# Expert slot capacity lowered from 128 to 110, with the slot-number constants changed to match

A Trainium2 kernel in raw Bass, reviewed for correctness before it was run.

## The reference

~~~python
import jax, jax.numpy as jnp
from jax import lax
import numpy as np
D_MODEL = 1024
BATCH = 1
SEQ = 256
DEPTH = 2
DEC_BATCH = 8
DEC_SEQ = 8
PAST_LEN = 1024
PAGE_SIZE = 128
N_A_LAYERS = DEPTH // 2
N_B_LAYERS = DEPTH - N_A_LAYERS
N_DENSE = (DEPTH + 1) // 2
N_MOE = DEPTH // 2
CHUNK = 128
N_GROUPS = 8
D_GATE = 2 * D_MODEL
N_HEADS = 8
Q_RANK = 3 * D_MODEL // 8
KV_RANK = D_MODEL // 4
D_NOPE = 128
D_ROPE = 64
D_V = 128
QBLOCK = 128
ROPE_THETA = 10000.0
D_FF = 2816
N_EXPERTS = 8
TOP_K = 2
EPS = 1e-6
ATTN_SCALE = (D_NOPE + D_ROPE) ** -0.5
kernel_name = 'yoco_chunk_gmlp_mla_moe_step'
def rmsnorm(x, g):
    xf = x.astype(jnp.float32)
    y = xf * lax.rsqrt(jnp.mean(xf * xf, axis=-1, keepdims=True) + EPS)
    return (y * g.astype(jnp.float32)).astype(x.dtype)
def rope(x, pos):
    half = D_ROPE // 2
    inv = ROPE_THETA ** (-jnp.arange(half, dtype=jnp.float32) / half)
    ang = pos.astype(jnp.float32)[:, None] * inv[None, :]
    shape = (ang.shape[0],) + (1,) * (x.ndim - 3) + (half,)
    cos = jnp.cos(ang).reshape(shape)
    sin = jnp.sin(ang).reshape(shape)
    xf = x.astype(jnp.float32)
    x1, x2 = xf[..., :half], xf[..., half:]
    return jnp.concatenate([x1 * cos - x2 * sin, x1 * sin + x2 * cos], axis=-1).astype(x.dtype)
def chunk_gmlp(x, norm_g, w_in, b_in, sgu_g, w_s, b_s, w_out, b_out):
    bsz, s, _ = x.shape
    L = min(s, CHUNK)
    h = rmsnorm(x, norm_g)
    z = jax.nn.gelu(h @ w_in + b_in)
    u, v = z[..., :D_GATE], z[..., D_GATE:]
    v = rmsnorm(v, sgu_g)
    vg = v.reshape(bsz, s // L, L, N_GROUPS, D_GATE // N_GROUPS)
    w = w_s[:, :L, :L] * jnp.tril(jnp.ones((L, L), w_s.dtype))
    mix = jnp.einsum('gij,bnjgc->bnigc', w, vg) + b_s[:, :L].T[None, None, :, :, None]
    out = (u * mix.reshape(bsz, s, D_GATE)) @ w_out + b_out
    return out, v
def dense_swiglu(h, wg, wu, wd):
    return (jax.nn.silu(h @ wg) * (h @ wu)) @ wd
def moe_swiglu(h, w_router, wg, wu, wd):
    shp = h.shape
    t = h.reshape(-1, D_MODEL)
    probs = jax.nn.softmax((t @ w_router).astype(jnp.float32), axis=-1)
    top_p, top_i = lax.top_k(probs, TOP_K)
    top_p = top_p / jnp.sum(top_p, axis=-1, keepdims=True)
    gates = jnp.sum(jax.nn.one_hot(top_i, N_EXPERTS, dtype=jnp.float32) * top_p[..., None], axis=-2)
    gates = gates.astype(h.dtype)
    def expert(acc, xs):
        wg_e, wu_e, wd_e, g_e = xs
        y = (jax.nn.silu(t @ wg_e) * (t @ wu_e)) @ wd_e
        return acc + g_e[:, None] * y, None
    out, _ = lax.scan(expert, jnp.zeros_like(t), (wg, wu, wd, gates.T))
    return out.reshape(shp)
def channel_mixer(x, layer, p):
    h = rmsnorm(x, p['f_norm_g'][layer])
    i = layer // 2
    if layer % 2 == 0:
        return dense_swiglu(h, p['d_w_gate'][i], p['d_w_up'][i], p['d_w_down'][i])
    return moe_swiglu(h, p['m_w_router'][i], p['m_w_gate'][i], p['m_w_up'][i], p['m_w_down'][i])
def shared_key_side(x, pos, kv_norm_g, w_dkv, kv_lat_g, w_kr, kr_g):
    h = rmsnorm(x, kv_norm_g)
    c = rmsnorm(h @ w_dkv, kv_lat_g)
    kr = rope(rmsnorm(h @ w_kr, kr_g), pos)
    return c, kr
def key_rms_scale(c, w_uk):
    k = jnp.einsum('tr,rhd->thd', c, w_uk).astype(jnp.float32)
    return lax.rsqrt(jnp.mean(k * k, axis=-1) + EPS)
def mla_attend_block(q_abs, q_rope, qpos, c, kr, r, kpos):
    s = (jnp.einsum('bqhr,bkr->bhqk', q_abs, c).astype(jnp.float32) * jnp.swapaxes(r, 1, 2)[:, :, None, :]
         + jnp.einsum('bqhd,bkd->bhqk', q_rope, kr).astype(jnp.float32))
    s = jnp.where(kpos[None, :] <= qpos[:, None], s * ATTN_SCALE, -jnp.inf)
    prob = jax.nn.softmax(s, axis=-1).astype(c.dtype)
    return jnp.einsum('bhqk,bkr->bqhr', prob, c)
def mla_attend(q_abs, q_rope, qpos, c, kr, r, kpos):
    bsz, q_len = q_abs.shape[:2]
    L = min(q_len, QBLOCK)
    nb = q_len // L
    def split(a):
        return jnp.swapaxes(a.reshape((bsz, nb, L) + a.shape[2:]), 0, 1)
    o = lax.map(lambda blk: mla_attend_block(blk[0], blk[1], blk[2], c, kr, r, kpos),
                (split(q_abs), split(q_rope), qpos.reshape(nb, L)))
    return jnp.swapaxes(o, 0, 1).reshape(bsz, q_len, N_HEADS, KV_RANK)
def mla_mixer(x, pos, c, kr, r, kpos, norm_g, w_dq, q_lat_g, w_uq, qn_g, qr_g, w_o, kn_g, w_uk, w_uv):
    bsz, s, _ = x.shape
    h = rmsnorm(x, norm_g)
    cq = rmsnorm(h @ w_dq, q_lat_g)
    q = jnp.einsum('bsr,rhd->bshd', cq, w_uq)
    qn = rmsnorm(q[..., :D_NOPE], qn_g)
    qr = rope(rmsnorm(q[..., D_NOPE:], qr_g), pos)
    q_abs = jnp.einsum('bshd,rhd->bshr', qn * kn_g, w_uk)
    o_lat = mla_attend(q_abs, qr, pos, c, kr, r, kpos)
    o = jnp.einsum('bshr,rhd->bshd', o_lat, w_uv)
    return o.reshape(bsz, s, N_HEADS * D_V) @ w_o
def trunk(x, pos, past_c, past_kr, p):
    v_rows = []
    c_new = kr_new = c_all = kr_all = r_all = kpos = None
    for layer in range(DEPTH):
        if layer < N_A_LAYERS:
            a = layer
            out, v = chunk_gmlp(x, p['a_norm_g'][a], p['a_w_in'][a], p['a_b_in'][a], p['a_sgu_g'][a],
                                p['a_w_s'][a], p['a_b_s'][a], p['a_w_out'][a], p['a_b_out'][a])
            x = x + out
            v_rows.append(v)
        else:
            if layer == N_A_LAYERS:
                c_new, kr_new = shared_key_side(x, pos, p['kv_norm_g'], p['w_dkv'], p['kv_lat_g'],
                                                p['w_kr'], p['kr_g'])
                if past_c is None:
                    c_all, kr_all, kpos = c_new, kr_new, pos
                else:
                    c_all = jnp.concatenate([past_c, c_new], axis=1)
                    kr_all = jnp.concatenate([past_kr, kr_new], axis=1)
                    kpos = jnp.arange(c_all.shape[1], dtype=jnp.int32)
                w_uk = p['w_uk']
                r_all = lax.map(lambda cb: key_rms_scale(cb, w_uk), c_all)
            b = layer - N_A_LAYERS
            x = x + mla_mixer(x, pos, c_all, kr_all, r_all, kpos, p['b_norm_g'][b], p['b_w_dq'][b],
                              p['b_q_lat_g'][b], p['b_w_uq'][b], p['b_qn_g'][b], p['b_qr_g'][b],
                              p['b_w_o'][b], p['kn_g'], p['w_uk'], p['w_uv'])
        x = x + channel_mixer(x, layer, p)
    return x, c_new, kr_new, jnp.stack(v_rows)
def setup_inputs(seed: int = 0) -> dict:
    key = jax.random.key(seed)
    ks = jax.random.split(key, 40)
    f32 = jnp.float32
    def nrm(k, shape, scale):
        return scale * jax.random.normal(k, shape, f32)
    def gain(k, shape):
        return 1.0 + 0.05 * jax.random.normal(k, shape, f32)
    n_pages = PAST_LEN // PAGE_SIZE
    n_pool = (5 * DEC_BATCH * n_pages) // 4
    perm = jax.random.permutation(ks[4], n_pool)[: DEC_BATCH * n_pages]
    page_table = perm.reshape(DEC_BATCH, n_pages).astype(jnp.int32)
    na, nb = N_A_LAYERS, N_B_LAYERS
    return {
        'x_prompt': nrm(ks[0], (BATCH, SEQ, D_MODEL), 1.0),
        'x_sample': nrm(ks[1], (DEC_BATCH, DEC_SEQ, D_MODEL), 1.0),
        'cache_latent': nrm(ks[2], (n_pool, PAGE_SIZE, KV_RANK), 1.0),
        'cache_krope': nrm(ks[3], (n_pool, PAGE_SIZE, D_ROPE), 1.0),
        'page_table': page_table,
        'a_norm_g': gain(ks[5], (na, D_MODEL)),
        'a_w_in': nrm(ks[6], (na, D_MODEL, 2 * D_GATE), D_MODEL ** -0.5),
        'a_b_in': nrm(ks[7], (na, 2 * D_GATE), 0.02),
        'a_sgu_g': gain(ks[8], (na, D_GATE)),
        'a_w_s': nrm(ks[9], (na, N_GROUPS, CHUNK, CHUNK), CHUNK ** -0.5),
        'a_b_s': 1.0 + nrm(ks[10], (na, N_GROUPS, CHUNK), 0.02),
        'a_w_out': nrm(ks[11], (na, D_GATE, D_MODEL), D_GATE ** -0.5),
        'a_b_out': nrm(ks[12], (na, D_MODEL), 0.02),
        'kv_norm_g': gain(ks[13], (D_MODEL,)),
        'w_dkv': nrm(ks[14], (D_MODEL, KV_RANK), D_MODEL ** -0.5),
        'kv_lat_g': gain(ks[15], (KV_RANK,)),
        'w_kr': nrm(ks[16], (D_MODEL, D_ROPE), D_MODEL ** -0.5),
        'kr_g': gain(ks[17], (D_ROPE,)),
        'kn_g': gain(ks[18], (D_NOPE,)),
        'w_uk': nrm(ks[19], (KV_RANK, N_HEADS, D_NOPE), KV_RANK ** -0.5),
        'w_uv': nrm(ks[20], (KV_RANK, N_HEADS, D_V), KV_RANK ** -0.5),
        'b_norm_g': gain(ks[21], (nb, D_MODEL)),
        'b_w_dq': nrm(ks[22], (nb, D_MODEL, Q_RANK), D_MODEL ** -0.5),
        'b_q_lat_g': gain(ks[23], (nb, Q_RANK)),
        'b_w_uq': nrm(ks[24], (nb, Q_RANK, N_HEADS, D_NOPE + D_ROPE), Q_RANK ** -0.5),
        'b_qn_g': gain(ks[25], (nb, D_NOPE)),
        'b_qr_g': gain(ks[26], (nb, D_ROPE)),
        'b_w_o': nrm(ks[27], (nb, N_HEADS * D_V, D_MODEL), (N_HEADS * D_V) ** -0.5),
        'f_norm_g': gain(ks[28], (DEPTH, D_MODEL)),
        'd_w_gate': nrm(ks[29], (N_DENSE, D_MODEL, D_FF), D_MODEL ** -0.5),
        'd_w_up': nrm(ks[30], (N_DENSE, D_MODEL, D_FF), D_MODEL ** -0.5),
        'd_w_down': nrm(ks[31], (N_DENSE, D_FF, D_MODEL), D_FF ** -0.5),
        'm_w_router': nrm(ks[32], (N_MOE, D_MODEL, N_EXPERTS), D_MODEL ** -0.5),
        'm_w_gate': nrm(ks[33], (N_MOE, N_EXPERTS, D_MODEL, D_FF), D_MODEL ** -0.5),
        'm_w_up': nrm(ks[34], (N_MOE, N_EXPERTS, D_MODEL, D_FF), D_MODEL ** -0.5),
        'm_w_down': nrm(ks[35], (N_MOE, N_EXPERTS, D_FF, D_MODEL), D_FF ** -0.5),
    }
def reference(x_prompt, x_sample, cache_latent, cache_krope, page_table,
              a_norm_g, a_w_in, a_b_in, a_sgu_g, a_w_s, a_b_s, a_w_out, a_b_out,
              kv_norm_g, w_dkv, kv_lat_g, w_kr, kr_g, kn_g, w_uk, w_uv,
              b_norm_g, b_w_dq, b_q_lat_g, b_w_uq, b_qn_g, b_qr_g, b_w_o,
              f_norm_g, d_w_gate, d_w_up, d_w_down, m_w_router, m_w_gate, m_w_up, m_w_down):
    p = {
        'a_norm_g': a_norm_g, 'a_w_in': a_w_in, 'a_b_in': a_b_in, 'a_sgu_g': a_sgu_g,
        'a_w_s': a_w_s, 'a_b_s': a_b_s, 'a_w_out': a_w_out, 'a_b_out': a_b_out,
        'kv_norm_g': kv_norm_g, 'w_dkv': w_dkv, 'kv_lat_g': kv_lat_g, 'w_kr': w_kr, 'kr_g': kr_g,
        'kn_g': kn_g, 'w_uk': w_uk, 'w_uv': w_uv,
        'b_norm_g': b_norm_g, 'b_w_dq': b_w_dq, 'b_q_lat_g': b_q_lat_g, 'b_w_uq': b_w_uq,
        'b_qn_g': b_qn_g, 'b_qr_g': b_qr_g, 'b_w_o': b_w_o,
        'f_norm_g': f_norm_g, 'd_w_gate': d_w_gate, 'd_w_up': d_w_up, 'd_w_down': d_w_down,
        'm_w_router': m_w_router, 'm_w_gate': m_w_gate, 'm_w_up': m_w_up, 'm_w_down': m_w_down,
    }
    pos_p = jnp.arange(x_prompt.shape[1], dtype=jnp.int32)
    y_p, lat_p, kr_p, _ = trunk(x_prompt, pos_p, None, None, p)
    n_seq, n_pages = page_table.shape
    past_len = n_pages * cache_latent.shape[1]
    past_c = cache_latent[page_table].reshape(n_seq, past_len, KV_RANK)
    past_kr = cache_krope[page_table].reshape(n_seq, past_len, D_ROPE)
    pos_s = past_len + jnp.arange(x_sample.shape[1], dtype=jnp.int32)
    y_s, lat_s, kr_s, v_s = trunk(x_sample, pos_s, past_c, past_kr, p)
    return (y_p, y_s, lat_p, kr_p, lat_s, kr_s, v_s)
_drawn_inputs = setup_inputs
def setup_inputs(seed=0):
    import zlib
    import numpy as np
    out = dict(_drawn_inputs(seed))
    spreads = {}
    factors = {'kn_g': 6.11, 'b_qn_g': 6.305, 'b_qr_g': 6.229}
    for name, (base, spread) in spreads.items():
        noise = np.random.default_rng([zlib.crc32(name.encode()), seed]).standard_normal(out[name].shape)
        drawn = base * np.exp(spread * noise) if base else spread * noise
        out[name] = __import__('jax').numpy.asarray(drawn.astype(out[name].dtype))
    for name, factor in factors.items():
        out[name] = (out[name] * factor).astype(out[name].dtype)
    return out
~~~

## The kernel before

This version passed the check below.

Parts that the change does not touch are left out, as marked.

~~~python
import concourse.bass as bass
from concourse import mybir
from contextlib import ExitStack
P = 128
D_MODEL, SEQ, DEC_BATCH, DEC_SEQ = 1024, 256, 8, 8
PAST_LEN, PAGE = 1024, 128
D_GATE, N_GROUPS, N_HEADS = 2048, 8, 8
Q_RANK, KV_RANK, D_NOPE, D_ROPE = 384, 256, 128, 64
D_FF, N_EXPERTS = 2816, 8
EPS = 1e-6
ATTN_SCALE = (D_NOPE + D_ROPE) ** -0.5
MASKED = -1e30
NT = 3
ROWS = [128, 128, DEC_BATCH * DEC_SEQ]
NTOK = sum(ROWS)
NSMP = ROWS[2]
KC = D_MODEL // P
N_PAGES = PAST_LEN // PAGE
FF_CH = D_FF // P
FF_BL = FF_CH // 2
NKEYS = PAST_LEN + NSMP
CAP = 128
MAX_EXTRA = 4
NITEM = N_EXPERTS + MAX_EXTRA
C_ID, C_TRIU, C_CAUS, C_BLK, C_REP, C_NEWM, C_IOTA = 0, 128, 256, 384, 448, 512, 1024
C_VALID, C_PRI, C_EIDX, C_COS, C_SIN = 1152, 1155, 1163, 1179, 1275
C_END = 1371
G_A, G_BU, G_F0, G_KV, G_B, G_QL, G_QN, G_KN, G_F1 = 0, 8, 24, 32, 40, 48, 51, 52, 53
G_END = 61
def tok(t):
    return slice(t * P, t * P + ROWS[t])
def yoco_step(nc, xp, xs_in, c_lat, c_kr, ptab, consts, cols, b_v, sgu_g, w_in, wsT, b_s, w_out, b_out,
              kv_lat_g, kr_g, qr_g, w_ckr, w_uk, w_ukT, w_uv, w_dq, w_uq, w_o, w_router,
              d_gu, d_down, m_gu, m_down, y_p, y_s, lat_p, kr_p, lat_s, kr_s, v_s):
    f32, i32 = mybir.dt.float32, mybir.dt.int32
    ALU, ACT, AX = mybir.AluOpType, mybir.ActivationFunctionType, mybir.AxisListType.X
    MUL, ADD, SUB = ALU.mult, ALU.add, ALU.subtract
    ctx = ExitStack()
    with ctx:
        def sb(name, shape, dt=f32):
            return ctx.enter_context(nc.sbuf_tensor(name, shape, dt))
        def sem(name):
            return ctx.enter_context(nc.semaphore(name))
        X = sb("X", [P, NT, D_MODEL])
        WSLOT, NW = 4096, 5
        W = sb("W", [P, NW * WSLOT])
        K = sb("K", [P, C_END])
        G = sb("G", [P, G_END])
        brow = sb("brow", [P, KV_RANK + 2 * D_ROPE])
        pages_i = sb("pages_i", [1, DEC_BATCH * N_PAGES], i32)
        st = sb("st", [P, 128])
        rs_m, rs_t = sb("rs_m", [P, 64]), sb("rs_t", [P, 64])
        ARENA = 107 * 256
        arena = sb("arena", [P, ARENA])
        def area(kb, *shape):
            at, n = int(kb * 256), 1
            for s in shape:
                n *= s
            assert at + n <= ARENA
            v = arena[:, at:at + n]
            if len(shape) == 2:
                return v.rearrange("p (a b) -> p a b", a=shape[0])
            if len(shape) == 3:
                return v.rearrange("p (a b c) -> p a b c", a=shape[0], b=shape[1])
            if len(shape) == 4:
                return v.rearrange("p (a b c d) -> p a b c d", a=shape[0], b=shape[1], c=shape[2])
            return v
        ident, triu, causal = K[:, C_ID:C_ID + P], K[:, C_TRIU:C_TRIU + P], K[:, C_CAUS:C_CAUS + P]
        iota = K[:, C_IOTA:C_IOTA + P]
        XS = area(60.5, NT, D_MODEL)
        hT = area(72.5, KC, NTOK)
        hbT = area(82.5, KC, NTOK)
        V = area(0, NT, D_GATE)
        uT = area(24, 16, NTOK)
        bv_bc = area(44, D_GATE)
        sgu_bc = area(52, D_GATE)
        vjunk = area(60.5, D_GATE)
        bs_raw = area(102.5, N_GROUPS, P)
        bs_bc = area(82.5, N_GROUPS, NTOK)
        ws = area(92.5, N_GROUPS, P)
        bout_bc = area(96.5, D_MODEL)
        ws_new = area(100.5, N_GROUPS, DEC_BATCH, DEC_SEQ)
        gtmp = area(102.5, 2, NTOK)
        wrep = area(105, N_GROUPS, DEC_SEQ)
        ffT = area(0, FF_CH, NTOK)
        sg = area(28, 2, NTOK)
        wuk = area(0, 2, N_HEADS * D_NOPE)
        wuv = area(8, 2, N_HEADS * P)
        Cn = area(16, NT, KV_RANK)
        KRn = area(19, NT, D_ROPE)
        cTn = area(20, 2, NTOK)
        krTn = area(22.5, NTOK)
        qrP = area(24, N_HEADS, SEQ)
        qrS = area(32, DEC_BATCH, N_HEADS, DEC_SEQ)
        qnT = area(34, N_HEADS, NTOK)
        wukT = area(44, N_HEADS, KV_RANK)
        cqs = area(52, NT, Q_RANK)
        cqT = area(56.5, 3, NTOK)
        Q = area(60.5, NT, N_HEADS, D_NOPE + D_ROPE)
        QR = area(78.5, NT, N_HEADS, D_ROPE)
        qjunk = area(84.5, N_HEADS, D_NOPE + D_ROPE)
        kjunk = area(102.5, N_HEADS, D_NOPE)
        krtmp = area(92.5, NT, D_ROPE)
        rope1, rope2 = area(94.5, N_HEADS, 32), area(95.5, N_HEADS, 32)
        krope1, krope2 = area(93.5, NT, 32), area(94, NT, 32)
        qaP = area(60.5, 2, N_HEADS, SEQ)
        Rb = area(76.5, N_HEADS, SEQ)
        qaS = area(88.5, DEC_BATCH, 2, N_HEADS * DEC_SEQ)
        OLTp = area(34, 2, N_HEADS, SEQ)
        sP = area(52, 2, SEQ)
        PTp = area(54, 2, 2, P)
        cT = area(34, 2, PAST_LEN)
        krT = area(42.25, PAST_LEN)
        S = area(46.35, NKEYS)
        stmp = area(52, NKEYS)
        Rs = area(56.25, NKEYS)
        RsN = area(23.75, NSMP)
        qab = area(25, 2, N_HEADS * DEC_SEQ)
        qrb = area(26, N_HEADS * DEC_SEQ)
        oT = area(60.5, N_HEADS, NTOK)
        sksb = area(74.5, N_PAGES, N_HEADS * DEC_SEQ)
        rnb = area(58, N_HEADS * DEC_SEQ)
        OLTs = area(70.5, DEC_BATCH, 2, N_HEADS, DEC_SEQ)
        Cpg = [area(92.5, N_PAGES, KV_RANK), area(76.5, N_PAGES, KV_RANK)]
        KRpg = [area(100.5, N_PAGES, D_ROPE), area(102.5, N_PAGES, D_ROPE)]
        PT = area(104.5, 9, N_HEADS * DEC_SEQ)
        sjunk = area(84.5, N_HEADS, D_NOPE)
        Sel = area(24, NT, P)
        SelT = area(26, NTOK)
        xgT = area(28, KC, P)
        gsil = area(32, 2, 256)
        hmul = area(34, 2, 256)
        hmT = area(36, 2, 2, P)
        yg = area(38, D_MODEL)
        gt = area(42, 24, 24)
        item_pos = area(45, NITEM, NT)
        item_gate = area(45.5, NITEM, NT)
        posc = area(46, NT)
        gatec = area(46.1, NT)
        gslot = area(46.2, 1)
        ones = area(50, P)
        wr = area(47, KC, N_EXPERTS)
        xtab = area(48, 8, 48)
        cnt_i = sb("cnt_i", [1, 1 + MAX_EXTRA], i32)
        SS, RSTD, SSV, RSV = 0, 4, 8, 12
        SCK, RCK = 16, 24
        SQL, RQL = 32, 36
        SKN = 40
        SQN, SQR = 64, 88
        PMX, PNM, PSUM_, PRC = 112, 114, 116, 118
        SMX, SNM, SSUM, SRC = 120, 121, 122, 123
        sks = sb("sks", [P, N_PAGES, N_HEADS])
        bank = [ctx.enter_context(nc.psum_tensor(f"bank{i}", [P, 512], f32)) for i in range(8)]
        s_const, s_x, s_rows, s_gm, s_mla, s_wr, s_pt = (sem(n) for n in (
            "const_loaded", "x_loaded", "rows_loaded", "gmlp_rows_loaded", "mla_weights_loaded",
            "router_loaded", "page_table_loaded"))
        w_ready = [sem(f"w_ready{i}") for i in range(NW)]
        w_used = sem("w_used")
        s_out, y_out = sem("keys_written"), sem("y_written")
        rnb_done = sem("new_key_rstd")
        s_zero = sem("zeroed")
        v_out = sem("v_rows_written")
        chain = sem("vector_chain")
        achain = sem("scalar_chain")
        x_ready = [sem(f"x_ready{i}") for i in range(5)]
        nsq = [sem(f"norm_squares{i}") for i in range(4)]
        nxs = [sem(f"norm_scaled{i}") for i in range(4)]
        ntr = [sem(f"norm_transposed{i}") for i in range(4)]
        nht = [sem(f"norm_evacuated{i}") for i in range(4)]
        (v_mm, v_biased, v_gelu, v_sq, v_norm, u_mm, u_done, rep_mm, ws_done, mix_mm, gu_done, gout_mm,
         g_mm, silu_done, up_mm, ff_done, dout_mm) = (sem(n) for n in (
             "v_mm", "v_biased", "v_gelu", "v_squares", "v_normed", "u_mm", "u_gelu", "ws_replicated",
             "ws_ready", "mix_mm", "gated", "gmlp_out_mm", "gate_mm", "silu_done", "up_mm", "ff_done",
             "dense_out_mm"))
        (ckr_mm, ckr_sq, c_new, kr_new, dq_mm, dq_sq, cq_scaled, cq_tr, cqT_done, ck_tr, ckT_done, kn_mm,
         kn_sq, kn_red, q_mm, q_copied, q_sq, q_scaled, qn_tr, qr_tr, qnT_done, qrT_done, qa_mm, qa_act, qa_dve,
         rb_mm, rb_done) = (sem(n) for n in (
             "ckr_mm", "ckr_squares", "c_new", "kr_new", "dq_mm", "dq_squares", "cq_scaled",
             "cq_transposed", "cqT_done", "ck_transposed", "ckT_done", "new_key_mm", "new_key_squares",
             "new_key_reduced", "q_mm", "q_copied", "q_squares", "q_scaled", "qn_transposed", "qr_transposed",
             "qnT_done", "qrT_done", "qabs_mm", "qabs_act", "qabs_dve", "r_spread", "r_copied"))
        (ps_mm, ps_max, ps_exp, ps_prob, pp_tr, pp_done, po_mm, po_done, oTp_mm, oTp_done, oTs_mm, oTs_done,
         wo_mm) = (sem(n) for n in (
             "p_scores_mm", "p_max", "p_exp", "p_prob", "p_prob_tr", "p_probT", "p_out_mm", "p_out",
             "oT_prompt_mm", "oT_prompt", "oT_sample_mm", "oT_sample", "wo_mm"))
        pg_ready = [sem("pages_ready0"), sem("pages_ready1")]
        (q_picked, pg_tr, pg_ev, kk_mm, kk_sq, kk_red, kk_rstd, sa_mm, sb_mm, sb_ev, rr_tr, rr_ev, ss_a, ss_done,
         se_exp, se_prob, st_tr, st_done, so_mm, so_done) = (sem(n) for n in (
             "query_picked", "page_transposed", "page_evacuated", "key_mm", "key_squares", "key_reduced",
             "key_rstd", "score_c_mm", "score_r_mm", "score_r_copied", "r_transposed", "r_evacuated",
             "score_c_read", "scores_max", "s_exp", "s_prob", "s_prob_tr", "s_probT", "s_out_mm", "s_out"))
        (lg_mm, lg_max, lg_exp, mask_done, cum_mm, table_done) = (sem(n) for n in (
            "logits_mm", "logits_max", "logits_exp", "routed", "ranks_mm", "tables_done"))
        gu_ready = [sem(f"expert_gu_ready{i}") for i in range(4)]
        dn_ready = [sem(f"expert_down_ready{i}") for i in range(2)]
        (gu_used, dn_used, e_silu, e_h, e_tr, e_trd, sel_done, ga_mm, ga_done, selT_mm, selT_done, y_mm, y_done,
         sc_mm, sc_done) = (sem(n) for n in (
             "expert_gu_mm", "expert_down_used", "expert_silu", "expert_h", "expert_h_tr", "expert_hT",
             "selection_done", "gather_mm", "gathered", "selT_mm", "selT_done", "expert_y_mm",
             "expert_y_gated", "scatter_mm", "scattered"))
        def rows_of(w, a, b):
            return w[a * P:b * P, :].rearrange("(k p) n -> p k n", p=P)
        items = []
        for n in list(range(4, 8)) + list(range(4)):
            items.append((rows_of(w_in, 0, KC)[:, :, n * 512:(n + 1) * 512], KC, 512))
        IT_OUT = len(items)
        items += [(rows_of(w_out, 4 * n, 4 * n + 4), 4, D_MODEL) for n in range(4)]
        IT_GU = len(items)
        items += [(d_gu[n], KC, 512) for n in range(FF_BL)]
        IT_DN = len(items)
        items += [(rows_of(d_down, 4 * n, min(4 * n + 4, FF_CH)), min(4, FF_CH - 4 * n), D_MODEL) for n in range(6)]
        IT_CK = len(items)
        items.append((rows_of(w_ckr, 0, KC), KC, KV_RANK + D_ROPE))
        IT_DQ = len(items)
        items.append((rows_of(w_dq, 0, KC), KC, Q_RANK))
        IT_UQ = len(items)
        items += [(rows_of(w_uq, 0, 3)[:, :, n * 768:(n + 1) * 768], 3, 768) for n in range(2)]
        IT_WO = len(items)
        items += [(rows_of(w_o, 4 * n, 4 * n + 4), 4, D_MODEL) for n in range(2)]
        def weights(n):
            _, k, c = items[n]
            return W[:, n % NW * WSLOT:n % NW * WSLOT + k * c].rearrange("p (k c) -> p k c", k=k)
# ... lines 223 to 226 left out
        GU_USES, DN_USES = [3, 3, 3, 2], [6, 5]
# ... lines 228 to 231 left out
        MG = {}
# ... lines 233 to 244 left out
        MGL = list(MG.values())
# ... lines 246 to 364 left out
        def _(act):
            A = nc.scalar.activation
# ... lines 367 to 409 left out
            for t in range(NT):
                R = slice(0, ROWS[t])
# ... lines 412 to 419 left out
            for t in range(NT):
                R = slice(0, ROWS[t])
# ... lines 422 to 434 left out
            for o in range(6):
                t, hf = o // 2, o % 2
                R = slice(0, ROWS[t])
# ... lines 438 to 442 left out
            for o in range(12):
                t, n = o // 4, o % 4
                R = slice(0, ROWS[t])
# ... lines 446 to 568 left out
        def _(dve):
            V_ = nc.vector
            TT, TS, STT, RED, CP = V_.tensor_tensor, V_.tensor_scalar, V_.scalar_tensor_tensor, V_.tensor_reduce, V_.tensor_copy
# ... lines 572 to 576 left out
            def rstd(out, mean, scale=1.0):
                n = out.shape[-1]
                R = slice(0, out.shape[0])
# ... lines 580 to 588 left out
            def norm(s, outs):
                for t in range(NT):
                    R = slice(0, ROWS[t])
# ... lines 592 to 620 left out
            for t in range(NT):
                R = slice(0, ROWS[t])
# ... lines 623 to 635 left out
            for t in range(NT):
                R = slice(0, ROWS[t])
# ... lines 638 to 656 left out
            for t in range(NT):
                R = slice(0, ROWS[t])
# ... lines 659 to 676 left out
            for t in range(NT):
                R = slice(0, ROWS[t])
# ... lines 679 to 687 left out
            for t in range(NT):
                R = slice(0, ROWS[t])
# ... lines 690 to 750 left out
            SEQ_LINKS = 15
# ... lines 752 to 797 left out
            NE, F, FA, FB = 14, 15, 16, 17
# ... lines 799 to 842 left out
            for k in range(2):
                i = TS(gt[:, F, 8 * k:8 * k + 8], g(NE, 8), float(CAP * (k + 1)), None, ALU.is_gt)
            link(i)
            link(CP(g(FA, 16), g(F, 16)))
# ... lines 847 to 853 left out
            for k in range(2):
                xp3 = xtab[:, 0, :].rearrange("p (t k e) -> p t k e", t=3, k=2)
                xg3 = xtab[:, 1, :].rearrange("p (t k e) -> p t k e", t=3, k=2)
                TS(xp3[:, :, k, :], g3(PO), -float(CAP * (k + 1)), None, ADD)
                i = CP(xg3[:, :, k, :], g3(GA))
            link(i)
# ... lines 860 to 870 left out
            def select(e, first=False):
# ... lines 872 to 875 left out
                for t in range(NT):
                    R = slice(0, ROWS[t])
# ... lines 878 to 928 left out
        def _(pe):
            T = nc.tensor.transpose
# ... lines 931 to 1104 left out
                    n, nkt = it - 1, (it - 1) % 2 + 1
                    pe.wait_ge(ps_prob, n + 1)
                    if n >= 2:
                        pe.wait_ge(pp_done, n - 1)
                    for k in range(nkt):
                        i = T(bank[2 + n % 2][:, k * P:(k + 1) * P], sP[:, n % 2, k * P:(k + 1) * P], ident)
                    i.then_inc(pp_tr, 1)
                if it >= 2:
                    n, nkt = it - 2, it % 2 + 1
                    pe.wait_ge(pp_done, n + 1)
                    if n >= 2:
                        pe.wait_ge(po_done, n - 1)
                    for r in range(2):
                        for k in range(nkt):
                            i = mm(bank[4 + n % 2][:, r * P:(r + 1) * P], Cn[:, k, r * P:(r + 1) * P], PTp[:, n % 2, k, :],
                                   start=(k == 0), stop=(k == nkt - 1))
                    i.then_inc(po_mm, 1)
            pe.wait_ge(po_done, 16)
            for h in range(N_HEADS):
                for r in range(2):
                    i = mm(bank[h][:, 0:SEQ], wuv[:, r, h * P:(h + 1) * P], OLTp[:, r, h, :], start=(r == 0), stop=(r == 1))
                i.then_inc(oTp_mm, 1)
            pe.wait_ge(oTp_done, 8)
            def page_tr(b, par, p):
                if p < 2:
                    pe.wait_ge(rr_ev, 2 * b) if not isinstance(b, int) or b else None
                if not (isinstance(b, int) and b == 0 and p < 2):
                    pe.wait_ge(pg_ev, 8 * b + p - 1)
                k = bank[4 + p % 2]
                for r in range(2):
                    T(k[:, r * P:(r + 1) * P], Cpg[par][:, p, r * P:(r + 1) * P], ident)
                T(k[0:64, 2 * P:3 * P], KRpg[par][:, p, :], ident).then_inc(pg_tr, 1)
            def outputs_mm(b, par):
                pe.wait_ge(s_const, 32)
                pe.wait_ge(se_prob, b + 1)
                for p in range(N_PAGES):
                    T(bank[6][:, p * 64:(p + 1) * 64], S[0:64, p * P:(p + 1) * P], ident[0:64, 0:64])
                T(bank[7][0:64, 0:64], S[0:64, PAST_LEN:NKEYS], ident[0:64, 0:64]).then_inc(st_tr, 1)
                pe.wait_ge(st_done, b + 1)
                for r in range(2):
                    o = bank[7][:, 128 + r * 64:192 + r * 64]
                    for p in range(N_PAGES):
                        mm(o, Cpg[par][:, p, r * P:(r + 1) * P], PT[:, p, :], start=(p == 0), stop=False)
                    i = mm(o, Cn[0:64, 2, r * P:(r + 1) * P], PT[0:64, 8, :], start=False, stop=True)
                i.then_inc(so_mm, 1)
            def seq_pe(b, par, kth, first):
                pe.wait_ge(pg_ready[par], 256 * kth + 256)
                page_tr(b, par, 0)
                for p in range(N_PAGES):
                    if p < N_PAGES - 1:
                        page_tr(b, par, p + 1)
                    pe.wait_ge(pg_ev, 8 * b + p + 1)
                    if not (first and p < 2):
                        pe.wait_ge(kk_sq, 8 * b + p - 1)
                    if not first and p < 2:
                        pe.wait_ge(sb_ev, 3 * b)
                        pe.wait_ge(ss_a, 3 * b)
                    for hf in range(2):
                        for r in range(2):
                            i = mm(bank[2 * (p % 2) + hf][:, :], cT[:, r, p * P:(p + 1) * P], wuk[:, r, hf * 512:(hf + 1) * 512],
                                   start=(r == 0), stop=(r == 1))
                    i.then_inc(kk_mm, 1)
                    if p == 3 and not first:
                        outputs_mm(b - 1, 1 - par)
                pe.wait_ge(q_picked, b + 1)
                if not first:
                    pe.wait_ge(so_done, b)
                for n in range(2):
                    for r in range(2):
                        i = mm(bank[6 + n][0:64, :], qab[:, r, :], cT[:, r, n * 512:(n + 1) * 512], start=(r == 0), stop=(r == 1))
                    i.then_inc(sa_mm, 1)
                pe.wait_ge(kk_sq, 8 * b + 8)
                for r in range(2):
                    mm(bank[2][0:64, 0:64], qab[:, r, :], cTn[:, r, SEQ:NTOK], start=(r == 0), stop=(r == 1))
                for n in range(2):
                    mm(bank[n][0:64, :], qrb[0:64, :], krT[0:64, n * 512:(n + 1) * 512], start=True, stop=True).then_inc(sb_mm, 1)
                mm(bank[2][0:64, 64:128], qrb[0:64, :], krTn[0:64, SEQ:NTOK], start=True, stop=True).then_inc(sb_mm, 1)
                pe.wait_ge(s_const, 32)
                pe.wait_ge(kk_rstd, b + 1)
                for n in range(2):
                    for p in range(4):
                        i = T(bank[4 + n][0:64, p * P:(p + 1) * P],
                              sksb[:, 4 * n + p, :], ident)
                    i.then_inc(rr_tr, 1)
            over_sequences(pe, seq_pe)
            outputs_mm(DEC_BATCH - 1, 1)
            pe.wait_ge(so_done, 8)
            for h in range(N_HEADS):
                if h >= 4:
                    pe.wait_ge(oTs_done, h - 3)
                for r in range(2):
                    i = mm(bank[h % 4][:, 0:NSMP], wuv[:, r, h * P:(h + 1) * P], OLTs[:, :, r, h, :], start=(r == 0), stop=(r == 1))
                i.then_inc(oTs_mm, 1)
            pe.wait_ge(oTs_done, 8)
            residual_mm(IT_WO, N_HEADS, lambda c, t: oT[:, c, tok(t)], None, wo_mm)
            norm(3)
            pe.wait_ge(s_wr, 16)
            for t in range(NT):
                for k in range(KC):
                    i = mm(bank[0][0:ROWS[t], 8 * t:8 * t + 8], hT[:, k, tok(t)], wr[:, k, :], start=(k == 0), stop=(k == KC - 1))
            i.then_inc(lg_mm, 1)
            pe.wait_ge(mask_done, 1)
            for t in range(NT):
                for u in range(t + 1):
                    mm(bank[1][:, 8 * t:8 * t + 8], triu if u == t else ones, gt[:, 8, 8 * u:8 * u + 8],
                       start=(u == 0), stop=(u == t))
            for u in range(NT):
                i = mm(bank[1][:, 24:32], ones, gt[:, 8, 8 * u:8 * u + 8], start=(u == 0), stop=(u == 2))
            i.then_inc(cum_mm, 1)
            def gather_mm(e, halves=(0, 1)):
                if 0 in halves:
                    pe.wait_ge(sel_done, e + 1)
                for hf in halves:
                    for k in range(4):
                        for t in range(NT):
                            R = slice(0, ROWS[t])
                            i = mm(bank[6 + hf][:, k * P:(k + 1) * P], XS[R, t, (4 * hf + k) * P:(4 * hf + k + 1) * P],
                                   Sel[R, t, :], start=(t == 0), stop=(t == 2))
                    i.then_inc(ga_mm, 1)
            def scatter_mm(e):
                pe.wait_ge(y_done, 2 * e + 2)
                for n in range(6):
                    t, hf = n // 2, n % 2
                    if n >= 2:
                        pe.wait_ge(sc_done, 6 * e + n - 1)
                    mm(bank[6 + hf][0:ROWS[t], :], SelT[:, tok(t)], yg[:, hf * 512:(hf + 1) * 512], start=True, stop=True)\
                        .then_inc(sc_mm, 1)
            def h_tr(e, j):
                pe.wait_ge(e_h, 11 * e + j + 1)
                wait_pair(pe, e_trd, e, j)
                for q in range(2):
                    i = T(bank[4 + j % 2][:, q * P:(q + 1) * P], hmul[:, j % 2, q * P:(q + 1) * P], ident)
                i.then_inc(e_tr, 1)
            def down_mm(e, j):
                pe.wait_ge(e_trd, 11 * e + j + 1)
                pe.wait_ge(dn_ready[j % 2], dn_count(e, j))
                if j == 0 and not (isinstance(e, int) and e == 0):
                    pe.wait_ge(y_done, 2 * e)
                for q in range(2):
                    for hf in range(2):
                        i = mm(bank[hf][:, :], hmT[:, j % 2, q, :], Wdn[j % 2][:, q, hf * 512:(hf + 1) * 512],
                               start=(j == 0 and q == 0), stop=(j == FF_BL - 1 and q == 1))
                i.then_inc(dn_used, 1)
            def pass_pe(e, prev, nxt):
                for j in range(FF_BL):
                    if j == 0:
                        pe.wait_ge(ga_done, 2 * e + 2)
                    pe.wait_ge(gu_ready[j % 4], gu_count(e, j))
                    wait_pair(pe, e_h, e, j)
                    for k in range(KC):
                        if k == 4 and j:
                            h_tr(e, j - 1)
                        i = mm(bank[2 + j % 2][:, :], xgT[:, k, :], Wgu[j % 4][:, k, :], start=(k == 0), stop=(k == KC - 1))
                    i.then_inc(gu_used, 1)
                    if j:
                        down_mm(e, j - 1)
                    if j == 1:
                        if prev:
                            scatter_mm(e - 1)
                            pe.wait_ge(sc_done, 6 * e)
                        for t in range(NT):
                            R = slice(0, ROWS[t])
                            T(bank[6][:, tok(t)], Sel[R, t, :], ident[R, R])
                        for t in range(NT):
                            R = slice(0, ROWS[t])
                            i = mm(bank[7][:, 0:1], Sel[R, t, :], gatec[R, t:t + 1], start=(t == 0), stop=(t == 2))
                        i.then_inc(selT_mm, 1)
                if nxt:
                    pe.wait_ge(selT_done, e + 1)
                    gather_mm(e + 1, (0,))
                h_tr(e, FF_BL - 1)
                if nxt:
                    gather_mm(e + 1, (1,))
                down_mm(e, FF_BL - 1)
                pe.wait_ge(dn_used, 11 * e + 11)
                pe.sem_inc(y_mm, 1)
            gather_mm(0)
            over_passes(pe, pass_pe)
            scatter_mm(N_EXPERTS - 1)
            def pe_further(i):
                e = i + N_EXPERTS
                pe.wait_ge(sc_done, 6 * e)
                gather_mm(e)
                pass_pe(e, False, False)
                scatter_mm(e)
            further(pe, pe_further)
_OUTS = [("y_p", (SEQ, D_MODEL)), ("y_s", (64, D_MODEL)), ("lat_p", (SEQ, KV_RANK)), ("kr_p", (SEQ, D_ROPE)),
         ("lat_s", (64, KV_RANK)), ("kr_s", (64, D_ROPE)), ("v_s", (64, D_GATE))]
def _constants():
    import numpy as np
    K = np.zeros((P, C_END), np.float32)
    r = np.arange(P)
    K[:, C_ID:C_ID + P] = np.eye(P)
    K[:, C_TRIU:C_TRIU + P] = r[:, None] <= r[None, :]
    K[:, C_CAUS:C_CAUS + P] = np.where(r[None, :] <= r[:, None], 0, MASKED)
    K[0:64, C_BLK:C_BLK + 64] = np.kron(np.eye(8), np.ones((8, 8)))
    K[0:8, C_REP:C_REP + 64] = np.tile(np.eye(8), (1, 8))
    h, q, b, b2, s = np.ix_(*[np.arange(8)] * 5)
    new = np.where((b == b2) & (s <= q) & (h >= 0), 0, MASKED)
    K[0:64, C_NEWM:C_NEWM + 512] = new.reshape(64, 512)
    K[:, C_IOTA:C_IOTA + P] = r[None, :]
    K[:, C_VALID:C_VALID + 3] = r[:, None] < np.array(ROWS)[None, :]
    K[:, C_PRI:C_PRI + 8] = np.arange(8, 0, -1)[None, :]
    K[:, C_EIDX:C_EIDX + 16] = np.tile(np.arange(8), 2)[None, :]
    pos = np.stack([r, r + P, PAST_LEN + r % DEC_SEQ], 1).astype(np.float32)
    half = D_ROPE // 2
    inv = np.float32(10000.0) ** (-np.arange(half, dtype=np.float32) / np.float32(half))
    ang = pos[:, :, None] * inv[None, None, :]
    K[:, C_COS:C_COS + 96] = np.cos(ang).reshape(P, 96)
    K[:, C_SIN:C_SIN + 96] = np.sin(ang).reshape(P, 96)
    return K
def kernel(**x):
    import numpy as np
    import concourse.bacc as bacc
    from concourse.bass_utils import run_bass_kernel_spmd
    x = {k: np.asarray(v) for k, v in x.items()}
    def columns(v):
        return v.reshape(-1, P).T
    def gate_up(g, u):
        n = g.shape[0]
        w = np.stack([a.reshape(n, KC, P, FF_BL, 256) for a in (g, u)], 4)
        return np.ascontiguousarray(w.transpose(0, 3, 2, 1, 4, 5)).reshape(n, FF_BL, P, KC * 512)
    G = np.concatenate([columns(x[k].reshape(-1)) if isinstance(k, str) else columns(k) for k in (
        "a_norm_g", x["a_b_in"][0, :D_GATE], x["f_norm_g"][0], "kv_norm_g", "b_norm_g", "b_q_lat_g", "b_qn_g",
        "kn_g", x["f_norm_g"][1])], 1)
    md = x["m_w_down"][0].reshape(N_EXPERTS, FF_BL, 2, P, D_MODEL).transpose(0, 1, 3, 2, 4)
    data = {
        "xp": x["x_prompt"][0], "xs_in": x["x_sample"].reshape(64, D_MODEL), "c_lat": x["cache_latent"],
        "c_kr": x["cache_krope"], "ptab": x["page_table"].reshape(1, -1), "consts": _constants(), "cols": G,
        "b_v": x["a_b_in"][:, D_GATE:], "sgu_g": x["a_sgu_g"], "w_in": x["a_w_in"][0],
        "wsT": x["a_w_s"][0].transpose(2, 0, 1), "b_s": x["a_b_s"].reshape(1, -1), "w_out": x["a_w_out"][0],
        "b_out": x["a_b_out"], "kv_lat_g": x["kv_lat_g"][None], "kr_g": x["kr_g"][None], "qr_g": x["b_qr_g"],
        "w_ckr": np.concatenate([x["w_dkv"], x["w_kr"]], 1), "w_uk": x["w_uk"].reshape(KV_RANK, -1),
        "w_ukT": x["w_uk"].transpose(2, 1, 0), "w_uv": x["w_uv"].reshape(KV_RANK, -1), "w_dq": x["b_w_dq"][0],
        "w_uq": x["b_w_uq"][0].reshape(Q_RANK, -1), "w_o": x["b_w_o"][0],
        "w_router": x["m_w_router"][0].reshape(KC, P, N_EXPERTS).transpose(1, 0, 2),
        "d_gu": gate_up(x["d_w_gate"], x["d_w_up"])[0].reshape(FF_BL, P, KC, 512), "d_down": x["d_w_down"][0],
        "m_gu": gate_up(x["m_w_gate"][0], x["m_w_up"][0]), "m_down": np.ascontiguousarray(md).reshape(N_EXPERTS, FF_BL, P, 2048),
    }
    nc = bacc.Bacc("TRN2", target_bir_lowering=False, num_devices=1)
    arrays, args = {}, {}
    for name, a in data.items():
        a = np.ascontiguousarray(a)
        arrays["in_" + name] = a
        args[name] = nc.dram_tensor("in_" + name, a.shape, mybir.dt.from_np(a.dtype), kind="ExternalInput").ap()
    for name, shape in _OUTS:
        args[name] = nc.dram_tensor("out_" + name, shape, mybir.dt.float32, kind="ExternalOutput").ap()
    yoco_step(nc, **args)
    r = run_bass_kernel_spmd(nc, [arrays], core_ids=[0]).results[0]
    y_p, y_s, lat_p, kr_p, lat_s, kr_s, v_s = (r["out_" + n] for n, _ in _OUTS)
    return (y_p[None], y_s.reshape(8, 8, -1), lat_p[None], kr_p[None], lat_s.reshape(8, 8, -1),
            kr_s.reshape(8, 8, -1), v_s.reshape(1, 8, 8, -1))
~~~

## The change

Each expert pass of the mixture-of-experts layer now takes at most 110 tokens instead of 128. An expert with more than 110 tokens hands the remainder to a further pass. The slot-number row holds 0 to 109 and then -5000, so that slots 110 to 127 match no token and stay empty. The tile shapes, matmuls and engine schedule are unchanged, and the further-pass path serves smaller overflows than before.

~~~diff
--- before.py
+++ after.py
@@ -18,9 +18,9 @@
 N_PAGES = PAST_LEN // PAGE
 FF_CH = D_FF // P
 FF_BL = FF_CH // 2
 NKEYS = PAST_LEN + NSMP
-CAP = 128
+CAP = 110
 MAX_EXTRA = 4
 NITEM = N_EXPERTS + MAX_EXTRA
 C_ID, C_TRIU, C_CAUS, C_BLK, C_REP, C_NEWM, C_IOTA = 0, 128, 256, 384, 448, 512, 1024
 C_VALID, C_PRI, C_EIDX, C_COS, C_SIN = 1152, 1155, 1163, 1179, 1275
@@ -1301,9 +1301,9 @@
     K[0:8, C_REP:C_REP + 64] = np.tile(np.eye(8), (1, 8))
     h, q, b, b2, s = np.ix_(*[np.arange(8)] * 5)
     new = np.where((b == b2) & (s <= q) & (h >= 0), 0, MASKED)
     K[0:64, C_NEWM:C_NEWM + 512] = new.reshape(64, 512)
-    K[:, C_IOTA:C_IOTA + P] = r[None, :]
+    K[:, C_IOTA:C_IOTA + P] = np.where(r < 110, r, -5000)[None, :]
     K[:, C_VALID:C_VALID + 3] = r[:, None] < np.array(ROWS)[None, :]
     K[:, C_PRI:C_PRI + 8] = np.arange(8, 0, -1)[None, :]
     K[:, C_EIDX:C_EIDX + 16] = np.tile(np.arange(8), 2)[None, :]
     pos = np.stack([r, r + P, PAST_LEN + r % DEC_SEQ], 1).astype(np.float32)
~~~

## The check

The check is the build for the chip, then a run in the instruction-level simulator with its race detector on. The run must end, and the outputs must be finite and agree with the reference within bounds. The ways it can end:

A. it passes
B. a data race: two accesses to the same memory (SBUF, PSUM or DRAM) that nothing orders, a PSUM bank conflict among them
C. a semaphore race: a wait that different increments can meet, or an increment or clear that is not ordered with a wait and can change what the wait sees
D. deadlock or hang: instructions wait on each other for ever, whether the build finds the cycle, the simulator stops, or the run times out
E. NaN or inf turns up in an output or on the way
F. wrong values: finite, but they differ from the reference by more than the check allows
G. a read of memory that was never written or still holds another tile's data, or an access out of bounds
H. the build refuses the kernel: no space, an operand or instruction that the hardware rules do not allow, or a check of the builder such as low-precision accumulation
I. the chip stops the program with an error

## The review, before the run

The edit changes no buffer, bank or semaphore declaration. It changes which tokens each pass takes, and perhaps how many passes `further` runs.

**Agreement of the two constants.** The first pass must take ranks 0..109, the second 110..219, the third 220..329. The flags use `float(CAP * (k + 1))` with `is_gt`, and the shifted positions use `-float(CAP * (k + 1))`. Both follow CAP. The literal 110 in `_constants` equals CAP, so ranks 110..127 match nothing in the first pass and become 0..17 in the second. No token is dropped or taken twice. Three passes cover 330 slots, and an expert can have at most 320 tokens.

**The value -5000.** A token already served has a shifted position between -220 and -1, so it cannot match. Should the unrouted marker happen to equal -5000, the token's gate should be zero, so its slot would scatter zero.

**Empty slots.** Columns 110..127 of `Sel` come out zero. Then `xgT`, `gslot` and those columns' share of the scatter are zero. Unfilled slots behaved like this before, so no unwritten byte is read.

**Number of further passes.** There are 640 assignments. At CAP 128, five overflows need 5*129 = 645, so `MAX_EXTRA = 4` was a proof. At CAP 110, five need only 555, so the bound no longer holds for every input. A fifth would index past `item_pos` and past the five words of `cnt_i`. The mean load is 80; five of eight experts above 110 would leave at most 85 tokens for the other three. Random router weights make that very unlikely, while one or two overflows are plausible.

**Further pass on the tensor engine, e = 8 + i.**
- Banks 6 and 7: `pe.wait_ge(sc_done, 6 * e)` comes before `gather_mm(e)`, so the previous scatter has been read. `ga_done` 2e+2 comes before the `Sel` transposes reuse bank 6 and the gate matmul reuses bank 7.
- With `prev` false, the skipped `sc_done` wait inside `pass_pe` has already been made in `pe_further`.
- `scatter_mm(e)` waits for `y_done` 2e+2. The gated result needs `gslot`, so banks 6 and 7 should have been evacuated by then. Later writes wait for `sc_done` 6e+n-1, the previous use of the same bank.
- Banks 0 and 1: `y_done` 2e comes before the first down matmul.
- Counts per pass are 2 on `ga_mm`, 11 on `gu_used`, `e_tr` and `dn_used`, 1 on `selT_mm` and `y_mm`, and 6 on `sc_mm`. The visible thresholds use the same multiples of e, so they stay continuous from pass 7 to pass 8.
- Weight slots use `gu_count(e, j)` and `dn_count(e, j)`, with 3+3+3+2 = 11 and 6+5 = 11 uses per pass. The ordinary passes already rely on these.

**Numerics.** Positions, counts and -5000 are small integers, exact in fp32. An overflow token's contribution to `X` is added in a later pass, which changes only the summation order.

**Shapes.** `np.where(...)[None, :]` is [1, 128] and broadcasts into the 128 columns before `C_VALID`. `xtab` rows hold 3*2*8 = 48 values.

**Least trusted place.** The extra-item table (`F`, `FA`, `FB`, `xtab`, `cnt_i`) and the other engines' halves of `further` deserve the least trust. The earlier version may have run with no overflow, in which case this change is the first to execute the further passes themselves. A wrong prefix sum would give wrong values, and a missed wait would give a race or a hang. The visible tensor-engine half is consistent, and its bodies are the ones the eight ordinary passes use.

Chances: A 0.74, B 0.05, C 0.03, D 0.04, E 0.01, F 0.08, G 0.03, H 0.01, I 0.01.

Forecast: A.

## The result

The version passed the check.

## An earlier try

An earlier version of this change gave wrong values:

~~~text
output 0 (1, 256, 1024): relative error 3.939e-06 (under 2e-2 is asked for); farthest at (0, 171, 383): 1.893707275390625 for 1.8937886953353882
output 1 (8, 8, 1024): relative error 4.402e-01 (under 2e-2 is asked for); farthest at (2, 5, 110): -22.576555252075195 for -2.8542044162750244
output 2 (1, 256, 256): relative error 8.120e-07 (under 2e-2 is asked for); farthest at (0, 215, 170): -2.622220754623413 for -2.622224807739258
output 3 (1, 256, 64): relative error 1.908e-06 (under 2e-2 is asked for); farthest at (0, 139, 1): 0.7738969922065735 for 0.7738592028617859
output 4 (8, 8, 256): relative error 7.754e-07 (under 2e-2 is asked for); farthest at (4, 1, 127): -1.333978533744812 for -1.333975076675415
output 5 (8, 8, 64): relative error 1.115e-05 (under 2e-2 is asked for); farthest at (2, 3, 1): 1.6607166528701782 for 1.6605432033538818
output 6 (1, 8, 8, 2048): relative error 6.390e-07 (under 2e-2 is asked for); farthest at (0, 5, 6, 1773): 7.186581611633301 for 7.1865644454956055
~~~

From that version to this one:

~~~diff
--- before.py
+++ after.py
@@ -1296,19 +1296,19 @@
     r = np.arange(P)
     K[:, C_ID:C_ID + P] = np.eye(P)
     K[:, C_TRIU:C_TRIU + P] = r[:, None] <= r[None, :]
     K[:, C_CAUS:C_CAUS + P] = np.where(r[None, :] <= r[:, None], 0, MASKED)
     K[0:64, C_BLK:C_BLK + 64] = np.kron(np.eye(8), np.ones((8, 8)))
     K[0:8, C_REP:C_REP + 64] = np.tile(np.eye(8), (1, 8))
     h, q, b, b2, s = np.ix_(*[np.arange(8)] * 5)
     new = np.where((b == b2) & (s <= q) & (h >= 0), 0, MASKED)
     K[0:64, C_NEWM:C_NEWM + 512] = new.reshape(64, 512)
-    K[:, C_IOTA:C_IOTA + P] = np.where(r < 110, r, -5)[None, :]
+    K[:, C_IOTA:C_IOTA + P] = np.where(r < 110, r, -5000)[None, :]
     K[:, C_VALID:C_VALID + 3] = r[:, None] < np.array(ROWS)[None, :]
     K[:, C_PRI:C_PRI + 8] = np.arange(8, 0, -1)[None, :]
     K[:, C_EIDX:C_EIDX + 16] = np.tile(np.arange(8), 2)[None, :]
     pos = np.stack([r, r + P, PAST_LEN + r % DEC_SEQ], 1).astype(np.float32)
     half = D_ROPE // 2
     inv = np.float32(10000.0) ** (-np.arange(half, dtype=np.float32) / np.float32(half))
     ang = pos[:, :, None] * inv[None, None, :]
     K[:, C_COS:C_COS + 96] = np.cos(ang).reshape(P, 96)
     K[:, C_SIN:C_SIN + 96] = np.sin(ang).reshape(P, 96)
~~~

## Which parts matter

Each of these was run through the same check:

- the change without its part at lines 22 to 22 (from `CAP = 128`) of the kernel before: gave wrong values ("output 0 (1, 256, 1024): relative error 3.939e-06 (under 2e-2 is asked for); farthest at (0, 171, 383): 1.893707275390625 for 1.8937886953353882 / output 1 (8, 8, 1024): relative error 9.442e-02 (under 2e-2 is asked for); farthest at (5, 7, 672): 1.4619337320327759 for 3.361654043197632 / output 2 (1, 256, 256): relative error 8.120e-07 (under 2e-2 is asked for); farthest at (0, 215, 170): -2.622220754623413 for -2.622224807739258")
- the change without its part at lines 1305 to 1305 (from `K[:, C_IOTA:C_IOTA + P] = r[None, :]`) of the kernel before: gave wrong values ("output 0 (1, 256, 1024): relative error 3.939e-06 (under 2e-2 is asked for); farthest at (0, 171, 383): 1.893707275390625 for 1.8937886953353882 / output 1 (8, 8, 1024): relative error 9.442e-02 (under 2e-2 is asked for); farthest at (5, 7, 672): 5.261359691619873 for 3.361654043197632 / output 2 (1, 256, 256): relative error 8.120e-07 (under 2e-2 is asked for); farthest at (0, 215, 170): -2.622220754623413 for -2.622224807739258")

## Why

**Selection by equal slot number.** A pass fills a slot when a token's position equals the slot's entry in the `C_IOTA` row. The line that makes `Sel` is among those left out, but the failing runs behave exactly this way. `float(CAP * (k + 1))` decides which experts need a further pass, and `-float(CAP * (k + 1))` shifts the positions for it. The constant row decides which positions a pass may serve. With 110 in both places, ranks 0 to 109 go to the first pass and rank 110 becomes slot 0 of the next.

**Both halves are needed, and the runs prove it with one number.**
- With `CAP = 128` kept and the new row, ranks 110 to 127 match nothing in the first pass, and a shift of 128 leaves them negative. They are dropped. At (5, 7, 672) the kernel gave 1.4619 for 3.3617, a deficit of 1.8997.
- With `CAP = 110` and the old row, the same ranks fill slots 110 to 127 and then return as slots 0 to 17. They are counted twice. At the same place the kernel gave 5.2614, an excess of 1.8997.
- The two relative errors are equal, 9.442e-02. One contribution was missing in one run and doubled in the other.

**The filler must equal no shifted position of a served token.** A token that the first pass served keeps its gate in the further pass (`CP(xg3[:, :, k, :], g3(GA))`). Only its position keeps it out: rank minus 110 lies in -110..-1, and rank minus 220 in -220..-1. The earlier try used -5. Rank 105 then has shifted position -5 and matches all eighteen slots 110 to 127, so its gated output is added eighteen more times. At (2, 5, 110) the kernel gave -22.577 for -2.854, an extra of -19.72, or about -1.10 for each of eighteen copies. No shifted rank reaches -5000, so the final row removes the match.

**Why only output 1 suffered.** Ranks come from `triu if u == t else ones`, so they follow token order and the 64 sample rows come last. In all three failing runs output 0 stays at 3.939e-06, so the misplaced ranks were sample tokens. An overflowing expert thus had at most 105 prompt tokens, and at most 105 + 64 = 169 tokens in all. With these inputs no expert needed a third pass.

**The further pass did run.** Both the doubling and the -5 error need it. The passing run therefore put `pe_further` under the race detector. There, `pe.wait_ge(sc_done, 6 * e)` orders banks 6 and 7 after the previous scatter. `pe.wait_ge(y_done, 2 * e)` makes the next writes of banks 0 and 1 wait for the previous pass's `y_done`.

**Empty slots stay finite.** `gather_mm` still writes all 128 columns of each chunk. Zero columns of `Sel` give zero columns of `xgT`, so nothing unwritten is read.

**What stays open.** The number of overflowing experts is not shown, nor whether the version before ran a further pass. `MAX_EXTRA = 4` was a proof at 128, since five further passes need at least 643 assignments and there are 640. At 110, five need at least 553, so the bound no longer covers every input. No run is shown to reach five further passes, and what the left-out code does then is not shown.

## On a chip

Nothing shown compares the simulator with a chip on this kernel, so agreement there, and the cost of the further passes, are open. The compared values are small integers, which the Trainium skill's page "VectorE: DVE Perf Modes" calls exact below 2^24, so the slot match itself should not depend on rounding. By the code, another input could still need more than `MAX_EXTRA` further passes (not run).

## The review in hindsight

The forecast was right. The deciding step was the range check on the filler: "A token already served has a shifted position between -220 and -1, so it cannot match." That is the property the earlier try lacked. The review also paired the literal 110 with `CAP` and followed ranks 110..127 through both passes, which is the pair that the two runs with a part left out confirm.

It gave the least trust to the further-pass path. The runs show that this path was executed, and it held. Its count of 5*111 = 555 against 640 (553 when two of the experts each need two further passes) points to a real loss of generality that these inputs did not expose.

One statement went beyond the code printed: "A fifth would index past `item_pos` and past the five words of `cnt_i`." The declared sizes are visible, but the lines that fill them, and any that clamp the count, are left out, so the result of a fifth overflow is unknown.

## What to carry to other kernels

When a selection compares positions with a row of slot numbers, a filler for dead slots must lie outside every value the positions can take in every pass, including the negative ones that a shift produces. A capacity held in two places must change in both: one alone drops the tokens between the two values, the other alone counts them twice. When a capacity shrinks, redo the count behind any fixed number of overflow passes.
